# FFN hidden activations transposed by DMA as two 16-bit planes instead of on TensorE, with w_in loads prefetched one chunk ahead

A Trainium2 kernel in Tile, reviewed for correctness before it was run.

## The reference

~~~python
import jax, jax.numpy as jnp
from jax import lax
import numpy as np
D_MODEL = 1024
BATCH = 1
SEQ = 256
DEPTH = 1
N_MIXERS = 2
ATTN_HEADS = 8
HEAD_DIM = D_MODEL // ATTN_HEADS
MOBA_BLOCK = 256
MOBA_TOPK = 3
Q_CHUNK = 16
CONV_WIDTH = 3
FFN_HIDDEN = ((-(-8 * D_MODEL // 3) + 255) // 256) * 256
RMS_EPS = 1e-6
N_ATTN_LAYERS = (DEPTH + N_MIXERS - 1) // N_MIXERS
N_CONV_LAYERS = DEPTH // N_MIXERS
kernel_name = "moba_shortconv_hybrid_trunk"
def rms_norm(x, g):
    xf = x.astype(jnp.float32)
    y = xf * lax.rsqrt(jnp.mean(xf * xf, axis=-1, keepdims=True) + RMS_EPS)
    return (y * g.astype(jnp.float32)).astype(x.dtype)
def moba_attention(h, w_qkv, w_o):
    B, S, _ = h.shape
    H, Dh, BS = ATTN_HEADS, HEAD_DIM, MOBA_BLOCK
    nb = -(-S // BS)
    pad = nb * BS - S
    qkv = jnp.einsum('bsd,de->bse', h, w_qkv).reshape(B, S, 3, H, Dh)
    q = jnp.transpose(qkv[:, :, 0], (0, 2, 1, 3))
    k = jnp.pad(jnp.transpose(qkv[:, :, 1], (0, 2, 1, 3)), ((0, 0), (0, 0), (0, pad), (0, 0)))
    v = jnp.pad(jnp.transpose(qkv[:, :, 2], (0, 2, 1, 3)), ((0, 0), (0, 0), (0, pad), (0, 0)))
    kb = k.reshape(B, H, nb, BS, Dh)
    vb = v.reshape(B, H, nb, BS, Dh)
    k_mean = jnp.mean(kb.astype(jnp.float32), axis=3)
    topk = min(MOBA_TOPK, nb)
    n_chunks = S // Q_CHUNK
    q_chunks = jnp.moveaxis(q.reshape(B, H, n_chunks, Q_CHUNK, Dh), 2, 0)
    starts = jnp.arange(n_chunks, dtype=jnp.int32) * Q_CHUNK
    b_ix = jnp.arange(B)[:, None, None, None]
    h_ix = jnp.arange(H)[None, :, None, None]
    blk_ids = jnp.arange(nb, dtype=jnp.int32)
    offs = jnp.arange(BS, dtype=jnp.int32)
    scale = Dh ** -0.5
    neg = jnp.finfo(jnp.float32).min
    def one_chunk(args):
        qc, start = args
        t = start + jnp.arange(Q_CHUNK, dtype=jnp.int32)
        own = t // BS
        gate = jnp.einsum('bhqd,bhnd->bhqn', qc.astype(jnp.float32), k_mean)
        past = blk_ids[None, :] < own[:, None]
        gate = jnp.where(past, gate, neg)
        _, sel = lax.top_k(gate, topk)
        own_b = jnp.broadcast_to(own[None, None, :, None], (B, H, Q_CHUNK, 1))
        idx = jnp.concatenate([sel, own_b], axis=-1)
        valid_blk = jnp.concatenate(
            [sel < own[None, None, :, None], jnp.ones((B, H, Q_CHUNK, 1), dtype=bool)], axis=-1)
        kpos = idx[..., None] * BS + offs
        mask = valid_blk[..., None] & (kpos <= t[None, None, :, None, None])
        kg = kb[b_ix, h_ix, idx]
        vg = vb[b_ix, h_ix, idx]
        s = jnp.einsum('bhqd,bhqnkd->bhqnk', qc, kg).astype(jnp.float32) * scale
        s = jnp.where(mask, s, neg)
        p = jax.nn.softmax(s.reshape(B, H, Q_CHUNK, -1), axis=-1).reshape(s.shape)
        return jnp.einsum('bhqnk,bhqnkd->bhqd', p.astype(vg.dtype), vg)
    out = lax.map(one_chunk, (q_chunks, starts))
    out = jnp.moveaxis(out, 0, 2).reshape(B, H, S, Dh)
    out = jnp.transpose(out, (0, 2, 1, 3)).reshape(B, S, H * Dh)
    return jnp.einsum('bse,ed->bsd', out, w_o)
def short_conv_mixer(h, w_in, conv_w, w_out):
    S = h.shape[1]
    bcx = jnp.einsum('bsd,de->bse', h, w_in)
    b_gate, c_gate, xt = jnp.split(bcx, 3, axis=-1)
    u = c_gate * xt
    up = jnp.pad(u, ((0, 0), (CONV_WIDTH - 1, 0), (0, 0)))
    conv = conv_w[0] * up[:, 0:S]
    for j in range(1, CONV_WIDTH):
        conv = conv + conv_w[j] * up[:, j:j + S]
    return jnp.einsum('bsd,de->bse', b_gate * conv, w_out)
def swiglu(h, w_in, w_out):
    g, u = jnp.split(jnp.einsum('bsd,df->bsf', h, w_in), 2, axis=-1)
    return jnp.einsum('bsf,fd->bsd', jax.nn.silu(g) * u, w_out)
def setup_inputs(seed: int = 0) -> dict:
    key = jax.random.key(seed)
    ks = jax.random.split(key, 12)
    D, F = D_MODEL, FFN_HIDDEN
    na, nc = N_ATTN_LAYERS, N_CONV_LAYERS
    f32 = jnp.float32
    def w(k, shape, fan_in):
        return jax.random.normal(k, shape, f32) * (fan_in ** -0.5)
    def gain(k, shape):
        return 1.0 + 0.05 * jax.random.normal(k, shape, f32)
    return {
        "x": jax.random.normal(ks[0], (BATCH, SEQ, D), f32),
        "attn_norm": gain(ks[1], (na, D)),
        "attn_w_qkv": w(ks[2], (na, D, 3 * ATTN_HEADS * HEAD_DIM), D),
        "attn_w_o": w(ks[3], (na, ATTN_HEADS * HEAD_DIM, D), ATTN_HEADS * HEAD_DIM),
        "conv_norm": gain(ks[4], (nc, D)),
        "conv_w_in": w(ks[5], (nc, D, 3 * D), D),
        "conv_w": w(ks[6], (nc, CONV_WIDTH, D), CONV_WIDTH),
        "conv_w_out": w(ks[7], (nc, D, D), D),
        "ffn_norm": gain(ks[8], (DEPTH, D)),
        "ffn_w_in": w(ks[9], (DEPTH, D, 2 * F), D),
        "ffn_w_out": w(ks[10], (DEPTH, F, D), F),
        "final_norm": gain(ks[11], (D,)),
    }
def reference(x, attn_norm, attn_w_qkv, attn_w_o, conv_norm, conv_w_in, conv_w, conv_w_out,
              ffn_norm, ffn_w_in, ffn_w_out, final_norm):
    for i in range(DEPTH):
        j = i // N_MIXERS
        if i % N_MIXERS == 0:
            x = x + moba_attention(rms_norm(x, attn_norm[j]), attn_w_qkv[j], attn_w_o[j])
        else:
            x = x + short_conv_mixer(rms_norm(x, conv_norm[j]), conv_w_in[j], conv_w[j], conv_w_out[j])
        x = x + swiglu(rms_norm(x, ffn_norm[i]), ffn_w_in[i], ffn_w_out[i])
    return rms_norm(x, final_norm)
_drawn_inputs = setup_inputs
def setup_inputs(seed=0):
    import zlib
    import numpy as np
    out = dict(_drawn_inputs(seed))
    spreads = {}
    factors = {'attn_norm': 2.971, 'ffn_norm': 3.823}
    for name, (base, spread) in spreads.items():
        noise = np.random.default_rng([zlib.crc32(name.encode()), seed]).standard_normal(out[name].shape)
        drawn = base * np.exp(spread * noise) if base else spread * noise
        out[name] = __import__('jax').numpy.asarray(drawn.astype(out[name].dtype))
    for name, factor in factors.items():
        out[name] = (out[name] * factor).astype(out[name].dtype)
    return out
~~~

## The kernel before

This version passed the check below.

~~~python
from contextlib import ExitStack
import numpy as np
import concourse.bass as bass
import concourse.tile as tile
from concourse import mybir
from concourse._compat import with_exitstack
from concourse.masks import make_identity
F32 = mybir.dt.float32
F32R = mybir.dt.float32r
AF = mybir.ActivationFunctionType
ALU = mybir.AluOpType
AX = mybir.AxisListType
P = 128
T = 256
NT = T // P
D = 1024
KD = D // P
H = 8
F = 2816
NF = F // P
NC = F // 256
EPS = 1e-6
NEG = -3.4028234663852886e38
SCALE = float(P) ** -0.5
WARM = 7
XK = 4
SEVEN = (0, 2, 4, 6, 8)
HALF = 5
HAT = [sum(896 if d in SEVEN else 512 for d in range(c)) for c in range(NC + 1)]
@with_exitstack
def trunk(ctx, tc, xT, x, g2, g3, wv, wqk, wo, w_in, w_out, out):
    nc = tc.nc
    PSUM = bass.MemoryType.PSUM
    const = ctx.enter_context(tc.tile_pool(name="const", bufs=1))
    home = ctx.enter_context(tc.tile_pool(name="home", bufs=1))
    SLOTS = {"first": HAT[NC], "second": HAT[HALF], "third": HAT[NC] - HAT[HALF]}
    def held(n, dtype, slot):
        return home.tile([P, SLOTS[slot]], dtype, name=slot)[:, :n]
    wpool = ctx.enter_context(tc.tile_pool(name="wpool", bufs=4))
    small = ctx.enter_context(tc.tile_pool(name="small", bufs=2))
    ps_mm = ctx.enter_context(tc.tile_pool(name="ps_mm", bufs=4, space=PSUM))
    ps_a = ctx.enter_context(tc.tile_pool(name="ps_a", bufs=2, space=PSUM))
    ps_b = ctx.enter_context(tc.tile_pool(name="ps_b", bufs=2, space=PSUM))
    def weights():
        return [wpool.tile([P, 2048], d, name=n) for d, n in ((F32, "raw"), (F32R, "hi"), (F32R, "lo"))]
    def fetch(tiles, src, a, b, pieces=1, queue=nc.sync):
        raw, hi, lo = (w[:, a:b] for w in tiles)
        if queue is not None:
            queue.dma_start(raw, src[:, a:b])
        n = (b - a) // pieces
        for i in range(0, b - a, n):
            s = slice(i, i + n)
            nc.scalar.copy(hi[:, s], raw[:, s])
            nc.vector.tensor_sub(lo[:, s], raw[:, s], hi[:, s].bitcast(F32))
    def load(src, pieces=2):
        tiles = weights()
        fetch(tiles, src, 0, 2048, pieces)
        return tiles[1:]
    def mm(o, lh, ll, rh, rl, first, last):
        nc.tensor.matmul(o, lhsT=lh, rhs=rh, start=first, stop=False)
        nc.tensor.matmul(o, lhsT=lh, rhs=rl, start=False, stop=False)
        nc.tensor.matmul(o, lhsT=ll, rhs=rh, start=False, stop=last)
    g2_bc = const.tile([P, D], F32, name="g_bc")
    x_sb = const.tile([P, NT, D], F32, name="x_sb")
    ident = const.tile([P, P], F32, name="ident")
    mask = const.tile([P, T], F32, name="mask")
    eps = const.tile([P, 1], F32, name="eps")
    idle = const.tile([P, 512], mybir.dt.bfloat16, name="idle")
    scr = const.tile([P, D], mybir.dt.bfloat16, name="scr")
    xT_sb = held(KD * (T + 1), F32, "second").rearrange("p (k t) -> p k t", k=KD)
    vu = [weights() for _ in range(KD // 2)]
    HEAD = (0, 256), (256, 512), (512, 1024)
    for i, (a, b) in enumerate(HEAD):
        (nc.sync if i else nc.scalar).dma_start(vu[0][0][:, a:b], wv[0, :, a:b])
        if i < 2:
            nc.sync.dma_start(xT_sb[:, i], xT[:, i])
    nc.vector.memset(idle, 0.0)
    nc.vector.memset(eps, EPS)
    nc.scalar.activation(scr[:, :1], eps, AF.Sqrt)
    pz = ps_b.tile([P, 512], F32, name="pb")
    for i in range(WARM):
        nc.tensor.matmul(pz, lhsT=idle[:, :P], rhs=idle, start=True, stop=True)
    make_identity(nc, ident)
    nc.gpsimd.memset(mask, 0.0)
    nc.gpsimd.affine_select(
        out=mask, in_=mask, compare_op=ALU.is_ge, fill=NEG, base=P, pattern=[[-1, T]], channel_multiplier=1
    )
    def rstd_of(ss, name, bias=eps):
        r = small.tile([P, 1], F32, name=name)
        nc.scalar.activation(r, ss, AF.Sqrt, bias=bias, scale=1.0 / D)
        nc.vector.reciprocal(r, r)
        return r
    with tc.tile_pool(name="attn2", bufs=2) as a2:
        xh = const.tile([P, KD, T], F32R, name="xh")
        xl = const.tile([P, KD, T], F32R, name="xl")
        oh, ol = held(2 * H * T, F32R, "first").rearrange("p (i h t) -> i p h t", i=2, h=H)
        third = held(D + T + 18 * P, F32, "third")
        v1, rbc = third[:, :D], third[:, D : D + T]
        head_sets = third[:, D + T :].rearrange("p (b i n) -> b i p n", b=2, i=3)
        r1 = []
        for k in range(KD):
            if k > 1:
                nc.sync.dma_start(xT_sb[:, k], xT[:, k])
            g = xT_sb[:, k, T:]
            if k == 0:
                nc.vector.tensor_scalar_mul(xh[:, k], xT_sb[:, k, :T], g)
            else:
                nc.scalar.activation(xh[:, k], xT_sb[:, k, :T], AF.Copy, scale=g)
            nc.vector.scalar_tensor_tensor(
                xl[:, k], xT_sb[:, k, :T], g, xh[:, k].bitcast(F32), op0=ALU.mult, op1=ALU.subtract
            )
            if k == 0:
                for a, b in HEAD:
                    fetch(vu[0], wv[0], a, b, queue=None)
            else:
                a = k % 2 * 1024
                fetch(vu[k // 2], wv[k // 2], a, a + 1024, 2 if k == 1 else 1)
            if k == XK:
                nc.sync.dma_start(x_sb, x)
            elif k - XK - 1 in range(NT):
                ss = small.tile([P, 1], F32, name="ss1")
                nc.scalar.activation(scr, x_sb[:, k - XK - 1], AF.Square, accum_out=ss)
                r1.append(rstd_of(ss, f"r1_{k}"))
        wk = {h: load(wqk[h]) for h in range(2)}
        pv = [[ps_mm.tile([P, 512], F32, name="pmm") for _ in range(2)] for _ in range(NT)]
        for k in range(KD):
            wh, wl = (w.rearrange("p (k n) -> p k n", k=2)[:, k % 2] for w in vu[k // 2][1:])
            for a, b in HEAD if k == 0 else ((0, 512), (512, 1024)):
                for l, r in ((xh, wh), (xl, wh), (xh, wl)):
                    for t in range(NT):
                        nc.tensor.matmul(
                            pv[t][a // 512][:, a % 512 : a % 512 + b - a],
                            lhsT=l[:, k, t * P : (t + 1) * P],
                            rhs=r[:, a:b],
                            start=k == 0 and a % 512 == 0 and l is xh and r is wh,
                            stop=k == KD - 1 and r is wl,
                        )
        vh, vl = held(2 * D, F32R, "second").rearrange("p (i d) -> i p d", i=2)
        pr = ps_b.tile([P, T], F32, name="pb")
        for t in range(NT):
            nc.tensor.transpose(pr[:, t * P : (t + 1) * P], r1[t].to_broadcast([P, P]), ident)
        nc.scalar.copy(rbc, pr)
        for n in range(2):
            ns = slice(n * 512, (n + 1) * 512)
            nc.scalar.activation(vh[:, ns], pv[0][n], AF.Copy, scale=r1[0])
            nc.vector.scalar_tensor_tensor(
                vl[:, ns], pv[0][n], r1[0], vh[:, ns].bitcast(F32), op0=ALU.mult, op1=ALU.subtract
            )
            nc.scalar.activation(v1[:, ns], pv[1][n], AF.Copy, scale=r1[1])
        qk, pn, pt = {}, {}, {}
        def project(h):
            wh, wl = (w.rearrange("p (k n) -> p k n", k=KD) for w in wk.pop(h))
            pk = ps_a.tile([P, 2, T], F32, name="pa") if h < 2 else ps_mm.tile([P, 2, T], F32, name="pmm")
            for j in range(2):
                js = slice(j * P, (j + 1) * P)
                for k in range(KD):
                    mm(pk[:, j], wh[:, k, js], wl[:, k, js], xh[:, k], xl[:, k], k == 0, k == KD - 1)
            f = a2.tile([P, 2 * T], F32, name="qk")
            nc.vector.tensor_tensor(
                f.rearrange("p (j t) -> p j t", j=2), pk, rbc[:, None, :].to_broadcast([P, 2, T]), op=ALU.mult
            )
            fh = a2.tile([P, 3 * P], F32R, name="qkh")
            fl = a2.tile([P, 3 * P], F32R, name="qkl")
            nc.scalar.copy(fh, f[:, P:])
            nc.vector.tensor_sub(fl, f[:, P:], fh.bitcast(F32))
            qk[h] = f, fh, fl
        def scores(h):
            ps = ps_b.tile([P, 3 * P], F32, name="pb")
            f, fh, fl = qk[h]
            nc.tensor.matmul(ps[:, :P], lhsT=f[:, :P], rhs=f[:, T : T + P], start=True, stop=True)
            mm(ps[:, P:], fh[:, :P], fl[:, :P], fh[:, P:], fl[:, P:], True, True)
            sm, ex, pn[h] = head_sets[h % 2]
            nm = a2.tile([P, 2], F32, name="nm")
            for t, s, m in ((0, slice(0, P), mask[:, P:]), (1, slice(P, 3 * P), mask)):
                nc.vector.tensor_tensor_reduce(
                    sm[:, s], ps[:, s], m, -SCALE, 3.4e38, op0=ALU.add, op1=ALU.min, accum_out=nm[:, t : t + 1]
                )
            sums = a2.tile([P, 2], F32, name="sums")
            for t, s in ((0, slice(0, P)), (1, slice(P, 3 * P))):
                nc.scalar.activation(
                    ex[:, s], sm[:, s], AF.Exp, bias=nm[:, t : t + 1], scale=-1.0, accum_out=sums[:, t : t + 1]
                )
            nc.vector.reciprocal(sums, sums)
            for t, s in ((0, slice(0, P)), (1, slice(P, 3 * P))):
                nc.vector.tensor_scalar_mul(pn[h][:, s], ex[:, s], sums[:, t : t + 1])
        def transpose_p(h):
            pp = ps_a.tile([P, 3 * P], F32, name="pa")
            for i in range(3):
                nc.tensor.transpose(pp[:, i * P : (i + 1) * P], pn[h][:, i * P : (i + 1) * P], ident)
            p0h = a2.tile([P, T], F32R, name="p0h")
            p0l = a2.tile([P, T], F32R, name="p0l")
            p1 = a2.tile([P, P], F32, name="p1")
            nc.scalar.copy(p0h, pp[:, :T])
            nc.vector.tensor_sub(p0l, pp[:, :T], p0h.bitcast(F32))
            nc.scalar.copy(p1, pp[:, T:])
            pt[h] = p0h, p0l, p1
        def attend(h):
            p0h, p0l, p1 = pt[h]
            po = ps_b.tile([P, T], F32, name="pb")
            hs = slice(h * P, (h + 1) * P)
            mm(po, vh[:, hs], vl[:, hs], p0h, p0l, True, False)
            nc.tensor.matmul(po[:, P:], lhsT=v1[:, hs], rhs=p1, start=False, stop=True)
            nc.scalar.copy(oh[:, h], po)
            nc.vector.tensor_sub(ol[:, h], po, oh[:, h].bitcast(F32))
        def follow(h):
            for step, i in ((attend, h - 3), (scores, h - 1), (transpose_p, h - 2)):
                if 0 <= i < H:
                    step(i)
        for h in range(H):
            if h > 1:
                wk[h] = load(wqk[h])
            project(h)
            follow(h)
        nc.sync.dma_start(g2_bc, g2.to_broadcast([P, D]))
        po = [[ps_mm.tile([P, 512], F32, name="pmm") for _ in range(2)] for _ in range(NT)]
        wo_u = [load(wo[i]) for i in range(4)]
        def wo_mm(h, t, n):
            wh, wl = (w.rearrange("p (k n) -> p k n", k=2)[:, h % 2] for w in wo_u[h // 2])
            ts, ns = slice(t * P, (t + 1) * P), slice(n * 512, (n + 1) * 512)
            mm(po[t][n], oh[:, h, ts], ol[:, h, ts], wh[:, ns], wl[:, ns], h == 0, h == H - 1)
        for h in range(5):
            for t in range(NT):
                for n in range(2):
                    wo_mm(h, t, n)
            if h:
                follow(H + h - 1)
        x1h = const.tile([P, KD, T], F32R, name="xh")
        x1l = const.tile([P, KD, T], F32R, name="xl")
        r2, xg = [], {}
        def turn_x1(t, n):
            px = ps_b.tile([P, 4, P], F32, name="pb")
            for j in range(4):
                nc.tensor.transpose(px[:, j], xg[t, n][:, j * P : (j + 1) * P], ident)
            ks, ts = slice(4 * n, 4 * n + 4), slice(t * P, (t + 1) * P)
            nc.scalar.copy(x1h[:, ks, ts], px)
            nc.vector.tensor_sub(x1l[:, ks, ts], px, x1h[:, ks, ts].bitcast(F32))
        for t in range(NT):
            ss2 = small.tile([P, 2], F32, name="ss2")
            for n in range(2):
                for h in range(5, H):
                    wo_mm(h, t, n)
                ns = slice(n * 512, (n + 1) * 512)
                nc.vector.tensor_add(x_sb[:, t, ns], po[t][n], x_sb[:, t, ns])
                xg[t, n] = small.tile([P, 512], F32, name="xg")
                nc.vector.tensor_mul(xg[t, n], x_sb[:, t, ns], g2_bc[:, ns])
                nc.scalar.activation(scr[:, ns], x_sb[:, t, ns], AF.Square, accum_out=ss2[:, n : n + 1])
                if (t, n) != (0, 0):
                    turn_x1(*((t, 0) if n else (t - 1, 1)))
            acc = small.tile([P, 1], F32, name="acc")
            nc.vector.scalar_tensor_tensor(acc, ss2[:, 0:1], 1.0 / D, eps, op0=ALU.mult, op1=ALU.add)
            r2.append(rstd_of(ss2[:, 1:2], f"r2_{t}", acc))
    g3_bc = const.tile([P, D], F32, name="g_bc")
    nc.sync.dma_start(g3_bc, g3.to_broadcast([P, D]))
    with tc.tile_pool(name="ffn2", bufs=2) as f2:
        hh = held(HAT[NC], F32R, "first")
        hls = held(HAT[HALF], F32R, "second"), held(HAT[NC] - HAT[HALF], F32R, "third")
        def parts(a, b):
            at = HAT[HALF]
            return hh[:, a:b], (hls[0][:, a:b] if a < at else hls[1][:, a - at : b - at])
        hs_ = {}
        def hidden(c):
            u = [load(w_in[2 * c + i]) for i in range(2)]
            pf = [ps_mm.tile([P, 2, 256], F32, name="pmm") for _ in range(NT)]
            order = [(k, t) for k in range(KD) for t in range(NT)]
            if c == 0:
                order.sort(key=lambda kt: kt[1])
            for k, t in order:
                if c == 0 and (k, t) == (0, 1):
                    turn_x1(1, 1)
                wh, wl = (w.rearrange("p (k n) -> p k n", k=4)[:, k % 4] for w in u[k // 4])
                ts = slice(t * P, (t + 1) * P)
                mm(pf[t].rearrange("p a b -> p (a b)"), x1h[:, k, ts], x1l[:, k, ts], wh, wl, k == 0, k == KD - 1)
            for t in range(NT):
                sg = f2.tile([P, 256], F32, name="sg")
                nc.scalar.activation(sg, pf[t][:, 0], AF.Silu, scale=r2[t])
                hs_[c, t] = f2.tile([P, 256], F32, name="hs", bufs=4)
                nc.vector.scalar_tensor_tensor(
                    hs_[c, t], pf[t][:, 1], r2[t], sg, op0=ALU.mult, op1=ALU.mult
                )
        def split(at, src):
            to = parts(at, at + int(np.prod(src.shape[1:])))
            h, l = (t.rearrange("p (a b) -> p a b", a=src.shape[1]) for t in to)
            nc.scalar.copy(h, src)
            nc.vector.tensor_sub(l, src, h.bitcast(F32))
        def turn(c, ph=None):
            if ph is None:
                ph = ps_a.tile([P, 2, T], F32, name="pa")
            for j in range(2):
                for t in range(NT):
                    nc.tensor.transpose(ph[:, j, t * P : (t + 1) * P], hs_[c, t][:, j * P : (j + 1) * P], ident)
            if c not in SEVEN:
                split(HAT[c], ph)
                return
            a11, a21, a12, a22 = (ph[:, j, t * P : (t + 1) * P] for j in range(2) for t in range(NT))
            split(HAT[c], ph[:, 0:1, :P])
            split(HAT[c] + P, ph[:, 1:2])
            fs = f2.tile([P, 4, P], F32, name="fs")
            fc = f2.tile([P, 2, P], F32, name="fc")
            nc.scalar.copy(fc, ph[:, :, P:])
            nc.vector.tensor_sub(fs[:, 0], a21, fc[:, 1])
            nc.vector.tensor_add(fs[:, 1], a11, fc[:, 0])
            nc.vector.scalar_tensor_tensor(fs[:, 2], fs[:, 0], -1.0, a11, op0=ALU.mult, op1=ALU.subtract)
            nc.vector.tensor_add(fs[:, 3], a12, fs[:, 2])
            split(HAT[c] + 3 * P, fs)
        for c in range(NC):
            hidden(c)
            if c > 0:
                turn(c - 1)
        def load_out(c):
            if c not in SEVEN:
                return load(w_out[c])
            raw, hi, lo = tiles = weights()
            rs, hs, ls = weights()
            nc.sync.dma_start(raw, w_out[c])
            def part(r, h, l, a, b):
                nc.scalar.copy(h[:, a:b], r[:, a:b])
                nc.vector.tensor_sub(l[:, a:b], r[:, a:b], h[:, a:b].bitcast(F32))
            part(raw, hi, lo, 0, 1536)
            nc.vector.tensor_tensor(
                rs[:, :1024].rearrange("p (a b) -> p a b", a=2),
                raw[:, 512:1536].rearrange("p (a b) -> p a b", a=2),
                raw[:, None, 1536:].to_broadcast([P, 2, 512]),
                op=ALU.add,
            )
            nc.vector.tensor_add(rs[:, 1024:1536], rs[:, :512], raw[:, 1024:1536])
            part(rs, hs, ls, 0, 1024)
            nc.vector.tensor_add(rs[:, 1536:], rs[:, 1024:1536], raw[:, :512])
            part(rs, hs, ls, 1024, 2048)
            return hi, lo, hs, ls
        def bank(pool, n=512):
            return pool.tile([P, n], F32, name="pmm" if pool is ps_mm else "pb" if pool is ps_b else "pa")
        ph_last = ps_a.tile([P, 2, T], F32, name="pa")
        acc7 = {i: bank(p) for i, p in ((2, ps_b), (1, ps_b), (3, ps_mm), (7, ps_mm), (5, ps_a), (6, ps_mm), (4, ps_mm))}
        SIDES = {2: (1, 0, 0), 1: (0, 0, 1), 3: (6, 0, 2), 7: (4, 2, 1), 5: (3, 2, 0), 6: (5, 2, 2), 4: (2, 2, 3)}
        begun = set()
        def seven_mm(c, ws):
            for i, (a, w, b) in SIDES.items():
                e = slice(b * 512, (b + 1) * 512)
                mm(acc7[i], *parts(HAT[c] + a * P, HAT[c] + (a + 1) * P), ws[w][:, e], ws[w + 1][:, e], i not in begun, c == SEVEN[-1] and i in (1, 5, 6, 7))
                begun.add(i)
        def eight_mm(c, ws, t, a, n, o, first=False, last=False):
            for j in range(2):
                at = HAT[c] + j * T + t * P
                e = slice(j * D + a, j * D + a + n)
                mm(o, *parts(at, at + P), ws[0][:, e], ws[1][:, e], first and j == 0, last and j == 1)
        TAIL = NC - 2
        wu = {}
        for c in range(TAIL):
            wu[c] = load_out(c)
            if c in SEVEN:
                seven_mm(c, wu[c])
                if c == 0:
                    turn(NC - 1, ph_last)
                    corners = {(0, 0): acc7[2], (0, 512): acc7[3], (1, 0): acc7[4], (1, 512): bank(ps_a)}
            else:
                for (t, a), o in corners.items():
                    eight_mm(c, wu[c], t, a, 512, o, (t, a) == (1, 512) and c == 1)
        for c in range(TAIL, NC):
            wu[c] = load_out(c)
        tmp = const.tile([P, 4, 512], F32, name="xl")
        xs = {k: x_sb[:, k[0], k[1] : k[1] + 512] for k in corners}
        nc.vector.tensor_add(xs[0, 0], acc7[1], xs[0, 0])
        nc.scalar.copy(tmp[:, 0], acc7[6])
        nc.vector.tensor_add(tmp[:, 1], acc7[1], tmp[:, 0])
        nc.vector.tensor_sub(xs[0, 512], xs[0, 512], tmp[:, 1])
        nc.scalar.copy(tmp[:, 2], acc7[5])
        nc.vector.tensor_add(tmp[:, 3], acc7[7], tmp[:, 1])
        nc.vector.tensor_sub(xs[0, 512], xs[0, 512], tmp[:, 2])
        nc.vector.tensor_sub(xs[1, 0], xs[1, 0], tmp[:, 3])
        nc.vector.tensor_add(tmp[:, 3], tmp[:, 3], tmp[:, 2])
        nc.vector.tensor_add(xs[1, 512], xs[1, 512], tmp[:, 3])
        y2 = const.tile([P, NT, D], F32, name="xh")
        last = bank(ps_b, 256)
        plan = (
            (0, corners[0, 0], (0, 512), (0, 512)),
            (0, corners[0, 512], (512, 1024), (512, 1024)),
            (1, corners[1, 0], (0, 512), (0, 512)),
            (1, corners[1, 512], (512, 768), (512, 1024)),
            (1, last, (768, 1024), (768, 1024)),
        )
        state = {}
        for i, (t, o, (a, b), (ra, rb)) in enumerate(plan):
            for c in range(TAIL, NC):
                eight_mm(c, wu[c], t, a, b - a, o[:, : b - a], o is last and c == TAIL, c == NC - 1)
            y = y2[:, t]
            xr = x_sb[:, t, ra:rb]
            nc.vector.tensor_add(xr, o, xr)
            if t not in state:
                state[t] = eps, []
            acc, left = state[t]
            for ss in left:
                nxt = small.tile([P, 1], F32, name="acc")
                nc.vector.scalar_tensor_tensor(nxt, ss, 1.0 / D, acc, op0=ALU.mult, op1=ALU.add)
                acc = nxt
            xd = x_sb[:, t, a:b]
            nc.vector.tensor_mul(y[:, a:b], xd, g3_bc[:, a:b])
            ss = small.tile([P, 1], F32, name="ss3")
            nc.scalar.activation(scr[:, a:b], xd, AF.Square, accum_out=ss)
            state[t] = acc, [ss]
            if b < D:
                continue
            r3 = rstd_of(ss, f"r3_{t}", acc)
            CUT = 640
            nc.vector.tensor_scalar_mul(y[:, :CUT], y[:, :CUT], r3)
            nc.scalar.activation(y[:, CUT:], y[:, CUT:], AF.Copy, scale=r3)
            rows = out[t * P : (t + 1) * P]
            nc.sync.dma_start(rows[:, :CUT], y[:, :CUT])
            nc.scalar.dma_start(rows[:, CUT:], y[:, CUT:])
def _layouts(x, attn_norm, attn_w_qkv, attn_w_o, ffn_norm, ffn_w_in, ffn_w_out, final_norm):
    x = x[0]
    w = attn_w_qkv[0].reshape(KD, P, 3, H, P)
    q, k, v = w[:, :, 0], w[:, :, 1], w[:, :, 2]
    def rows(a):
        n = a.shape[0] // (2 * P)
        return a.reshape(n, 2, P, D).transpose(0, 2, 1, 3).reshape(n, P, 2 * D)
    qk = q.transpose(2, 1, 0, 3)[:, :, :, None], k.transpose(2, 1, 0, 3)[:, :, :, None]
    wqk = np.concatenate(qk, axis=3).reshape(H, P, 2048)
    w_out = rows(ffn_w_out[0])
    for c in SEVEN:
        w_out[c] = w_out[c].reshape(P, 4, 512)[:, [2, 0, 3, 1]].reshape(P, 2048)
    w_in = ffn_w_in[0].reshape(2, 4, P, 2, NC, 256)
    return {
        "xT": np.concatenate([x.T, attn_norm[0][:, None]], axis=1).reshape(KD, P, T + 1).transpose(1, 0, 2),
        "x": x.reshape(NT, P, D).transpose(1, 0, 2),
        "g2": ffn_norm[0].reshape(1, D),
        "g3": final_norm.reshape(1, D),
        "wv": rows(v.reshape(D, D)),
        "wqk": wqk,
        "wo": rows(attn_w_o[0]),
        "w_in": w_in.transpose(4, 0, 2, 1, 3, 5).reshape(2 * NC, P, 2048),
        "w_out": w_out,
    }
def kernel(**inputs):
    import concourse.bacc as bacc
    from concourse.bass_utils import run_bass_kernel_spmd
    names = ["x", "attn_norm", "attn_w_qkv", "attn_w_o", "ffn_norm", "ffn_w_in", "ffn_w_out", "final_norm"]
    laid = _layouts(**{n: np.asarray(inputs[n]) for n in names})
    nc = bacc.Bacc("TRN2", target_bir_lowering=False, num_devices=1)
    arrays, args = {}, []
    for n, a in laid.items():
        a = np.ascontiguousarray(a)
        arrays[f"in_{n}"] = a
        args.append(nc.dram_tensor(f"in_{n}", a.shape, mybir.dt.from_np(a.dtype), kind="ExternalInput").ap())
    out = nc.dram_tensor("out_y", (T, D), F32, kind="ExternalOutput").ap()
    with tile.TileContext(nc) as tc:
        trunk(tc, *args, out)
    r = run_bass_kernel_spmd(nc, [arrays], core_ids=[0])
    return r.results[0]["out_y"].reshape(1, T, D)
~~~

## The change

The change takes the FFN hidden transposes off TensorE. Each chunk's fp32 result is split into low and high uint16 planes, turned by one crossbar DMA transpose on the sync queue, and woven back into fp32 in SBUF by a later `join`. The `w_in` loads are issued one chunk early so that they hide behind the current chunk's matmuls. PSUM staging of the transposes disappears, and with it the `fc` copy that kept VectorE to one PSUM operand.

~~~diff
--- before.py
+++ after.py
@@ -6,8 +6,9 @@
 from concourse._compat import with_exitstack
 from concourse.masks import make_identity
 F32 = mybir.dt.float32
 F32R = mybir.dt.float32r
+U16 = mybir.dt.uint16
 AF = mybir.ActivationFunctionType
 ALU = mybir.AluOpType
 AX = mybir.AxisListType
 P = 128
@@ -51,12 +52,17 @@
         for i in range(0, b - a, n):
             s = slice(i, i + n)
             nc.scalar.copy(hi[:, s], raw[:, s])
             nc.vector.tensor_sub(lo[:, s], raw[:, s], hi[:, s].bitcast(F32))
-    def load(src, pieces=2):
-        tiles = weights()
-        fetch(tiles, src, 0, 2048, pieces)
+    def load(src, pieces=2, raw=None):
+        tiles = [wpool.tile([P, 2048], F32, name="raw") if raw is None else raw]
+        tiles += [wpool.tile([P, 2048], F32R, name=n) for n in ("hi", "lo")]
+        fetch(tiles, src, 0, 2048, pieces, queue=nc.sync if raw is None else None)
         return tiles[1:]
+    def early(src):
+        raw = wpool.tile([P, 2048], F32, name="raw")
+        nc.sync.dma_start(raw, src)
+        return raw
     def mm(o, lh, ll, rh, rl, first, last):
         nc.tensor.matmul(o, lhsT=lh, rhs=rh, start=first, stop=False)
         nc.tensor.matmul(o, lhsT=lh, rhs=rl, start=False, stop=False)
         nc.tensor.matmul(o, lhsT=ll, rhs=rh, start=False, stop=last)
@@ -257,10 +263,11 @@
         def parts(a, b):
             at = HAT[HALF]
             return hh[:, a:b], (hls[0][:, a:b] if a < at else hls[1][:, a - at : b - at])
         hs_ = {}
+        ahead = {i: early(w_in[i]) for i in range(2)}
         def hidden(c):
-            u = [load(w_in[2 * c + i]) for i in range(2)]
+            u = [load(w_in[i], raw=ahead.pop(i)) for i in (2 * c, 2 * c + 1)]
             pf = [ps_mm.tile([P, 2, 256], F32, name="pmm") for _ in range(NT)]
             order = [(k, t) for k in range(KD) for t in range(NT)]
             if c == 0:
                 order.sort(key=lambda kt: kt[1])
@@ -269,44 +276,62 @@
                     turn_x1(1, 1)
                 wh, wl = (w.rearrange("p (k n) -> p k n", k=4)[:, k % 4] for w in u[k // 4])
                 ts = slice(t * P, (t + 1) * P)
                 mm(pf[t].rearrange("p a b -> p (a b)"), x1h[:, k, ts], x1l[:, k, ts], wh, wl, k == 0, k == KD - 1)
+            hs_[c] = f2.tile([P, 2, NT, P], F32, name="hs", bufs=1)
             for t in range(NT):
                 sg = f2.tile([P, 256], F32, name="sg")
                 nc.scalar.activation(sg, pf[t][:, 0], AF.Silu, scale=r2[t])
-                hs_[c, t] = f2.tile([P, 256], F32, name="hs", bufs=4)
                 nc.vector.scalar_tensor_tensor(
-                    hs_[c, t], pf[t][:, 1], r2[t], sg, op0=ALU.mult, op1=ALU.mult
+                    hs_[c][:, :, t],
+                    pf[t][:, 1].rearrange("p (j f) -> p j f", j=2),
+                    r2[t],
+                    sg.rearrange("p (j f) -> p j f", j=2),
+                    op0=ALU.mult,
+                    op1=ALU.mult,
                 )
         def split(at, src):
             to = parts(at, at + int(np.prod(src.shape[1:])))
             h, l = (t.rearrange("p (a b) -> p a b", a=src.shape[1]) for t in to)
             nc.scalar.copy(h, src)
             nc.vector.tensor_sub(l, src, h.bitcast(F32))
-        def turn(c, ph=None):
-            if ph is None:
-                ph = ps_a.tile([P, 2, T], F32, name="pa")
-            for j in range(2):
-                for t in range(NT):
-                    nc.tensor.transpose(ph[:, j, t * P : (t + 1) * P], hs_[c, t][:, j * P : (j + 1) * P], ident)
+        turned_ = {}
+        def turn(c):
+            planes = f2.tile([P, 2, 4 * P], U16, name="planes", bufs=1)
+            nc.scalar.copy(planes, hs_[c].bitcast(U16).rearrange("p j t (f w) -> p w (j t f)", w=2))
+            turned = f2.tile([P, 2, 4 * P], U16, name="turned")
+            turned_[c] = turned
+            nc.sync.dma_start_transpose(
+                turned.rearrange("p w (b t) -> p (w b) t", b=4), planes.rearrange("p w n -> p (w n)")
+            )
+        def join(c):
+            turned = turned_.pop(c)
+            ph = f2.tile([P, 2, T], F32, name="ph", bufs=1)
+            tc.keep_in_program_order(
+                nc.scalar.copy(
+                    ph.bitcast(U16).rearrange("p j (t w) -> p (j t) w", w=2), turned.rearrange("p w n -> p n w")
+                )
+            )
             if c not in SEVEN:
                 split(HAT[c], ph)
                 return
             a11, a21, a12, a22 = (ph[:, j, t * P : (t + 1) * P] for j in range(2) for t in range(NT))
             split(HAT[c], ph[:, 0:1, :P])
             split(HAT[c] + P, ph[:, 1:2])
-            fs = f2.tile([P, 4, P], F32, name="fs")
-            fc = f2.tile([P, 2, P], F32, name="fc")
-            nc.scalar.copy(fc, ph[:, :, P:])
-            nc.vector.tensor_sub(fs[:, 0], a21, fc[:, 1])
-            nc.vector.tensor_add(fs[:, 1], a11, fc[:, 0])
+            fs = f2.tile([P, 4, P], F32, name="fs", bufs=1)
+            nc.vector.tensor_sub(fs[:, 0], a21, a22)
+            nc.vector.tensor_add(fs[:, 1], a11, a21)
             nc.vector.scalar_tensor_tensor(fs[:, 2], fs[:, 0], -1.0, a11, op0=ALU.mult, op1=ALU.subtract)
             nc.vector.tensor_add(fs[:, 3], a12, fs[:, 2])
             split(HAT[c] + 3 * P, fs)
         for c in range(NC):
+            for i in range(2 * c + 2, min(2 * c + 4, 2 * NC)):
+                ahead[i] = early(w_in[i])
             hidden(c)
             if c > 0:
                 turn(c - 1)
+            if c > 1:
+                join(c - 2)
         def load_out(c):
             if c not in SEVEN:
                 return load(w_out[c])
             raw, hi, lo = tiles = weights()
@@ -328,9 +353,8 @@
             part(rs, hs, ls, 1024, 2048)
             return hi, lo, hs, ls
         def bank(pool, n=512):
             return pool.tile([P, n], F32, name="pmm" if pool is ps_mm else "pb" if pool is ps_b else "pa")
-        ph_last = ps_a.tile([P, 2, T], F32, name="pa")
         acc7 = {i: bank(p) for i, p in ((2, ps_b), (1, ps_b), (3, ps_mm), (7, ps_mm), (5, ps_a), (6, ps_mm), (4, ps_mm))}
         SIDES = {2: (1, 0, 0), 1: (0, 0, 1), 3: (6, 0, 2), 7: (4, 2, 1), 5: (3, 2, 0), 6: (5, 2, 2), 4: (2, 2, 3)}
         begun = set()
         def seven_mm(c, ws):
@@ -343,17 +367,21 @@
                 at = HAT[c] + j * T + t * P
                 e = slice(j * D + a, j * D + a + n)
                 mm(o, *parts(at, at + P), ws[0][:, e], ws[1][:, e], first and j == 0, last and j == 1)
         TAIL = NC - 2
+        PLAIN = [c for c in range(TAIL) if c not in SEVEN]
         wu = {}
         for c in range(TAIL):
             wu[c] = load_out(c)
             if c in SEVEN:
                 seven_mm(c, wu[c])
                 if c == 0:
-                    turn(NC - 1, ph_last)
+                    turn(NC - 1)
+                    join(NC - 2)
                     corners = {(0, 0): acc7[2], (0, 512): acc7[3], (1, 0): acc7[4], (1, 512): bank(ps_a)}
             else:
+                if c == PLAIN[0]:
+                    join(NC - 1)
                 for (t, a), o in corners.items():
                     eight_mm(c, wu[c], t, a, 512, o, (t, a) == (1, 512) and c == 1)
         for c in range(TAIL, NC):
             wu[c] = load_out(c)
~~~

## The check

The check is the build for the chip, then a run in the instruction-level simulator with its race detector on. The run must end, and the outputs must be finite and agree with the reference within bounds. The ways it can end:

A. it passes
B. a data race: two accesses to the same memory (SBUF, PSUM or DRAM) that nothing orders, a PSUM bank conflict among them
C. a semaphore race: a wait that different increments can meet, or an increment or clear that is not ordered with a wait and can change what the wait sees
D. deadlock or hang: instructions wait on each other for ever, whether the build finds the cycle, the simulator stops, or the run times out
E. NaN or inf turns up in an output or on the way
F. wrong values: finite, but they differ from the reference by more than the check allows
G. a read of memory that was never written or still holds another tile's data, or an access out of bounds
H. the build refuses the kernel: no space, an operand or instruction that the hardware rules do not allow, or a check of the builder such as low-precision accumulation
I. the chip stops the program with an error

## The review, before the run

**Slots of `hs` (bufs=1).** `hidden(c)` writes `hs_[c]` before `turn(c - 1)` reads `hs_[c-1]`, so the only slot is claimed ahead of its last reader in code order.
- The release needs the ScalarE copy into `planes`. On ScalarE only the chunk's weight copies and its two Silus stand before that copy.
- The Silus need `sg` slots, which chunk c-1's VectorE writes have already freed.
- `planes` needs only transpose c-2 to be finished.
- Nothing in this chain waits on the blocked VectorE write, so there is no cycle even if every engine stays in code order.

**`turned` (bufs=2), `ph`, `fs`, `planes` (bufs=1).** `turn(c-1)` needs `turned` of chunk c-3, and `join(c-3)` ran one trip earlier. At the end, `turn(10)` needs `join(8)`, done at c=10. `tc.keep_in_program_order` on the join copy adds order only. Everything traced before a join can finish without anything after it, so no cycle arises there.

**Coverage of chunks.** The main loop runs `turn` 0..9 and `join` 0..8. The output loop adds `turn(10)` and `join(9)` at c=0, and `join(10)` at `PLAIN[0]` = 1. `seven_mm(0)` reads chunk 0, joined at c=2. Chunks 9 and 10 are read only in the final `plan`, so every read of `parts` follows its write.

**Weight prefetch.** At trip c, `raw` holds chunk c (2 tiles) and chunk c+1 (2 tiles), exactly 4 slots. The new pair waits for the splits of chunk c-1. The `ahead` keys are 0,1, then 2c+2 and 2c+3, stopping at 21, so each `pop` finds its key. `queue=None` skips the second DMA. `hi` and `lo` need two slots per chunk out of four.

**Transpose layout.**
- `hs` is [token, j, t, f], and `planes[q, w, b*128+f]` has b = (j,t). The merge is legal because the u16 strides are 2, 256 and 512.
- The transpose gives `turned[f, w, b*128+q]` from 8 blocks of 128×128.
- The join writes `[P, 512, 2]` with w innermost, so `ph[f, j, t*128+q]` matches the old PSUM layout, and all 2048 bytes per partition are written.
- This assumes the 3-D destination means block, then row, which is the natural reading of a [128, 1024] source.

**Numerics.** ScalarE computes in fp32, so integers up to 65535 survive both u16 copies and the words are rebuilt bit for bit. The sums in `fs` are unchanged: `fc[:, 1]` was a22 and `fc[:, 0]` was a21. They may be read directly now that `ph` is in SBUF.

**SBUF space per partition.** The new pool holds `sg` 2048, `hs` 2048, `planes` 2048, `turned` 4096, `ph` 2048 and `fs` 2048, or 14336 bytes. The `attn2` pool that occupied this region earlier needs about 15.5 KB and fitted.

**PSUM.** `pa` loses its `ph` users, leaving `acc7[5]` and `corners[1, 512]` on two banks. Start flags are unchanged. The four `ps_mm` accumulators wait for chunks 9 and 10 to be evacuated, which depends only on earlier work.

**DMA rules.** The Trainium skill (DMA: Bandwidth & Descriptors) asks for HWDGE, 2-byte elements, a partition count that is a multiple of 16, an SBUF destination and 32-byte alignment, all met here. All transposes use `nc.sync`, a single stream, so the two-stream corruption cannot occur. The consumer waits on `turned`, a tracked tile.

**Least trusted place.** `nc.sync.dma_start_transpose` with an SBUF uint16 source and a 3-D destination, together with the size-changing `bitcast(U16)`. A builder limit on dtype or shape would be a refusal; a different block order would give wrong values. The skill's dtype row names bf16 and fp16, while uint16 merely has the same width. No line of code contradicts the use.

A 0.70, B 0.03, C 0.01, D 0.06, E 0.01, F 0.07, G 0.02, H 0.09, I 0.01

Forecast: A

## The result

The version passed the check. It also gave the right result on a Trainium2 chip.

## Why

The pass, together with a right result on the chip, settles the overall outcome. No run left a part out, so the reasons below come from the code. Every slip named below is not run.

**The single `hs` slot.** In code order the waiter comes first. It is the VectorE write of `hs_[c]` inside `hidden(c)`. The holder is `hs_[c-1]`, and its last reader is `nc.scalar.copy(planes, ...)` in `turn(c - 1)`, which is written after `hidden(c)`.

That reader does not depend on the waiter. The Silus in front of it on ScalarE need `pf` and an `sg` slot. The two `sg` slots were freed by chunk c-1's VectorE operations. `planes` needs only the transpose of chunk c-2. So the copy runs, the slot is freed and the VectorE write follows. Had some ScalarE instruction between that write and the `planes` copy read `hs_[c]`, the wait could close into a cycle with ScalarE held in order.

**`turned` and the joins.** `turn(c - 1)` fills one of two slots. The earlier user of that slot, chunk c-3, was read by `join(c-3)` one trip before. Turns cover 0 to 9 in the main loop and 10 at output trip 0. Joins cover 0 to 8 in the main loop, then `join(NC - 2)` and `join(NC - 1)`. Without `join(NC - 2)`, chunk 9's columns of `hh` and of its low part would never be written, yet `eight_mm` reads them in the final `plan`.

**Prefetch.** At trip c the `raw` tag holds two tiles of chunk c and two of chunk c+1, which fills `bufs=4`. The new pair reuses slots whose last readers are the splits of chunk c-1, earlier in code. `min(2 * c + 4, 2 * NC)` stops the keys at 21, and each `ahead.pop(i)` finds its entry.

**Layout.** `planes` column w·512 + b·128 + f holds half w of feature f in block b, with b running over (j, t). The transpose destination `"p w (b t) -> p (w b) t"` puts token q of that block at w·512 + b·128 + q on partition f. The join reads `"p w n -> p n w"` and rebuilds each word with half 0 first. The result is the old `[feature, j, t*128+q]` order. A swap of j and t in the block order, or of the two halves, would have given finite wrong values or wild bit patterns. The run confirms that the three-dimensional destination means block, then column.

**Bits.** Both weaving copies run on ScalarE with uint16 at each end. Integers up to 65535 are exact in fp32, so each fp32 word survives.

**Dropping `fc`.** `fc[:, 0]` was a21 and `fc[:, 1]` was a22, so the new sums are the same. They are legal because `ph` is now an SBUF tile. The Trainium skill (PSUM — Partial Sum Buffer) says VectorE reads a second PSUM tensor input as zeros. Removing `fc` while leaving `ph` in PSUM would have given `a21 - a22` and `a11 + a21` two PSUM tensor inputs.

**Space.** The `ffn2` pool grows from 12288 to 14336 bytes per partition. `attn2`, which is closed before it opens, already used about 15.5 KB.

**Not settled.** The code shown does not define `tc.keep_in_program_order`, so whether the kernel needs it is open. No timing is shown, so the benefit of the change is open too. uint16 passed the builder and the chip in this shape only.

## On a chip

A simulator pass alone leaves open whether the crossbar transpose behaves the same on silicon: the Trainium skill (DMA: Bandwidth & Descriptors) says transposes in flight on two descriptor streams can silently corrupt both outputs. The code issues every transpose from `nc.sync`, which avoids that case, and the reported Trainium2 result was right. How many chip runs stand behind that result is not shown.

## The review in hindsight

The forecast of A was right. Two steps decided it: the walk from `hs` to `planes`, which showed that the late reader depends on nothing the early writer holds back, and the index trace through `planes`, `turned` and `ph`, which came out in the old layout. The counts of turns, joins and `raw` tiles closed the rest.

Two statements were firmer than their support. "`tc.keep_in_program_order` on the join copy adds order only" is an assumption about a call that nothing shown defines. "met here" for the transpose rules was reached by restating the dtype limit as "2-byte elements". The review itself noted later that the row names bf16 and fp16, and gave H 0.09 in all. The run shows that uint16 is accepted in this use. The least trusted place was well chosen, since no code or page shown states the block order of the 3-D destination; the run confirmed it.

## What to carry to other kernels

When a tile's slot count is cut so that its next writer stands before its last reader in the code, follow the reader's own needs: it is safe only if none of them leads back to the waiting writer. When a transpose moves to another engine, write out one element's index at each stage, halves and blocks included, and compare it with the old layout. When work is delayed by a trip or two, count that the leftovers are issued after the loop and before their first reader. When an operand moves between PSUM and SBUF, check again which copies existed only because of where it was.
